# A change to a kernel

A Trainium2 kernel in raw Bass. Each change is traced through the code before it is run; then its result is given, and at the end why.

## The inputs

From the reference program:

~~~python
D_MODEL = 1024
BATCH = 1
SEQ = 512
DEPTH = 2
N_A_LAYERS = DEPTH // 2
N_B_LAYERS = DEPTH - N_A_LAYERS
LRU_WIDTH = D_MODEL * 3 // 2
LRU_BLOCKS = 16
LRU_BLOCK_W = LRU_WIDTH // LRU_BLOCKS
CONV_WIDTH = 4
LRU_C = 8.0
N_Q_HEADS = 16
N_KV_HEADS = 2
GROUP = N_Q_HEADS // N_KV_HEADS
HEAD_DIM = 64
ATT_WIDTH = N_Q_HEADS * HEAD_DIM
WINDOW = 128
BLOCK = 128
EPS = 1e-6
DEPTH_2 = 1
GRID_W = 64
A_HEADS = D_MODEL // (2 * HEAD_DIM)
A_KV_HEADS = A_HEADS // 4
A_WINDOW = 128
A_BLOCK = 128
B_HEADS = D_MODEL // (2 * HEAD_DIM)
B_KH_MAX = 8
B_KW = 16
D_FF = 4 * D_MODEL
A_WIDTH = A_HEADS * HEAD_DIM
A_KV_WIDTH = A_KV_HEADS * HEAD_DIM
B_WIDTH = B_HEADS * HEAD_DIM
IN_WIDTH = A_WIDTH + 2 * A_KV_WIDTH + 3 * B_WIDTH + 2 * D_MODEL
_drawn_inputs = setup_inputs
def setup_inputs(seed=0):
    out = dict(first_inputs(seed))
    for name, value in second_inputs(seed + 1).items():
        if name != "x":
            out[name + "_2"] = value
    return out
def setup_inputs(seed=0):
    import zlib
    import numpy as np
    out = dict(_drawn_inputs(seed))
    spreads = {}
    factors = {'a_norm_g': 5.0,
     'a_gate_r_b': 8.0,
     'a_gate_i_b': 8.0,
     'kv_norm_g': 8.0,
     'k_norm_g': 8.0,
     'b_norm_g': 8.0,
     'q_norm_g': 8.0,
     'sinks': 27.527,
     'norm_mix_2': 8.0,
     'b_gate_2': 200.0,
     'sink_2': 8.0,
     'rpb_2': 43.338,
     'norm_mlp_2': 25.368,
     'norm_final_2': 22.863}
    for name, (base, spread) in spreads.items():
        noise = np.random.default_rng([zlib.crc32(name.encode()), seed]).standard_normal(out[name].shape)
        drawn = base * np.exp(spread * noise) if base else spread * noise
        out[name] = __import__('jax').numpy.asarray(drawn.astype(out[name].dtype))
    for name, factor in factors.items():
        out[name] = (out[name] * factor).astype(out[name].dtype)
    return out
~~~

## The kernel

This version passes the check below. Parts that the changes do not touch are left out, as marked.

~~~python
import concourse.bass as bass
from concourse import mybir
from contextlib import ExitStack
import numpy as np
F = mybir.dt.float32
R = mybir.dt.float32r
ACT = mybir.ActivationFunctionType
ALU = mybir.AluOpType
S = 512
D = 1024
KD = 8
LW = 1536
NBLK = 4
UT = 8
# ... lines 15 to 21 stand in the diff
               ("br", 12), ("bi", 12), ("lam", 12), ("bg", 16), ("gq", 1), ("gk", 1), ("sinks", 16), ("sink2", 8)]:
    PAR[_n] = (PAR_N, PAR_N + _w)
    PAR_N += _w
CST = {}
CST_N = 0
for _n, _w in [("ones", 128), ("qs1", 8), ("qs2", 4), ("eps", 1), ("hind", 2), ("ident", 128), ("perm", 128), ("D1", 256),
               ("D2", 384)]:
    CST[_n] = (CST_N, CST_N + _w)
    CST_N += _w
SL1 = [2.0 ** (-0.5 * (h + 1)) for h in range(16)]
SL2 = [2.0 ** (-1.0 * (h + 1)) for h in range(8)]
HBR, HBI, P4, N4, HBG, NSK, NSK2, GQ8, TMP = 0, 12, 24, 36, 48, 64, 80, 88, 96
class Stream:
    def __init__(self, e):
        self.e, self.had = e, {}
    def wait_ge(self, sem, value):
        if self.had.get(id(sem), 0) < value:
            self.had[id(sem)] = value
            self.e.wait_ge(sem, value)
def merge(lanes):
    heads = []
    for n, lane in enumerate(lanes):
        tick = next(lane, None)
        if tick is not None:
            heads.append((tick, n, lane))
    while heads:
        first = min(heads, key=lambda h: (h[0], h[1]))
        heads.remove(first)
        tick = next(first[2], None)
        if tick is not None:
            heads.append((max(tick, first[0]), first[1], first[2]))
class Chunks:
    def __init__(self):
        self.tiles, self.of, self.bank, self.frees, self.evicted, self.before = [], [], {}, {}, {}, {}
        self.end, self.ring, self.at, self.n_dve, self.n_act, self.user = {}, 7, 0, 0, 0, {}
    def take(self, name):
        b = self.at % self.ring
        self.at = b + 1
        self.bank[name], self.before[name], self.user[b] = b, self.user.get(b), name
    def run(self, name, k0, k1, k):
        for i in range(k0, k1):
# ... lines 63 to 74 stand in the diff
        for name in names:
            self.run(name, 0, ks, k)
        for name in names:
            self.run(name, ks, k, k)
    def one(self, name, k):
        self.take(name)
        self.run(name, 0, k, k)
    def seq(self, names, k, head, ks):
        self.group(names[:head], k, ks)
        for name in names[head:]:
            self.one(name, k)
def gemm_plan():
    ch = Chunks()
    for g in range(4):
        if g == 0:
            for c in range(3):
                ch.take(("conv", c))
            for i in range(0, KD, 2):
                for c in range(3):
                    ch.run(("conv", c), i, i + 2, KD)
        else:
            for c in range(3 * g, 3 * g + 3):
# ... lines 97 to 106 stand in the diff
    for c in range(1, 4):
        ch.one(("bq", c), KD)
    ch.one(("kv", 1), KD)
    ch.ring = 2
    for c in range(4, 16):
        ch.one(("bq", c), KD)
    ch.ring = 3
    ch.group([("wb", j) for j in range(3)], KD, 4)
    ch.ring = 7
    for j in range(3, KD):
        ch.one(("wb", j), KD)
    ch.ring = 3
    ch.group([("z", 4), ("z", 5)], KD, 7)
    for c in (0, 1, 2, 3, 10, 11, 12, 13):
        ch.one(("z", c), KD)
    for c in range(4):
        ch.one(("z", 14 + c), KD)
        if c:
            ch.take(("vt", c - 1))
    ch.one(("z", 6), KD)
    ch.take(("vt", 3))
    for c in (7, 8, 9):
        ch.one(("z", c), KD)
    for j in range(KD):
        ch.one(("z", 18 + j), KD)
        ch.one(("pa", j), 4)
    ch.one(("z", 26), KD)
    ch.one(("z", 27), KD)
    ch.ring = 7
    for j in range(KD):
        ch.one(("pb", j), 4)
        if j < 6:
            ch.one(("z", 28 + j), KD)
# ... lines 140 to 144 left out
def build(nc, xT, wst, par, cst, sel, nbias, out):
    ctx = ExitStack()
    with ctx:
# ... lines 148 to 153 left out
        ch = gemm_plan()
        n_tiles = len(ch.tiles)
        assert n_tiles == wst.shape[0] * UT, (n_tiles, wst.shape)
        end = ch.end
        xt = sb("xt", [128, KD, S])
        raw_t = sb("raw", [128, NRAW, UT * 128])
        wh_t = sb("wh", [128, NHL, UT * 128], R)
        wl_t = sb("wl", [128, NHL, UT * 128], R)
# ... lines 162 to 171 left out
        bank = [ctx.enter_context(nc.psum_tensor(f"ps{i}", [128, 512], F))[:, :] for i in range(8)]
        SB, TB, PV, NB = (3, 4), (5, 6), 7, 7
        ph = ExitStack()
        xsh_t = sb("xsh", [128, 4, S], R, ph)
        xsl_t = sb("xsl", [128, 4, S], R, ph)
# ... lines 177 to 245 left out
        warm_done, tile_done, nb_done, n4_done = sem("warm_done"), sem("tile_done"), sem("nb_done"), sem("n4_done")
# ... lines 247 to 250 left out
        exp_lam, ci_done, xsh_done, th_done, gate_read, a_done, t_done, q2_done, c_done, yh_done = (
            sem(n) for n in ("exp_lam", "ci_done", "xsh_done", "th_done", "gate_read", "a_done", "t_done", "q2_done",
# ... lines 253 to 260 left out
        xsl_done, silu_done, ix_done, c2_done, scan_done, y_done = (
            sem(n) for n in ("xsl_done", "silu_done", "ix_done", "c2_done", "scan_done", "y_done"))
# ... lines 263 to 280 left out
        lo, hi = slice(0, 64), slice(64, 128)
        x_part = [0, 1, 2, 2, 3, 3, 4, 4]
        def blk(n):
            return slice(n * 128, n * 128 + 128)
        A_X = end["silu", 11] + 1
        A_END = end["wa", 7] + 1
        B_X = end["bq", 15] + 1
        B_END = end["wb", 7] + 1
        C_X = end["z", 33] + 1
        C_END = end["wc", 7] + 1
        STARTS = [0, A_END, B_END, C_END]
        DRV_ALL = 8
        ev_at, last = {}, 0.0
        for name in sorted(end, key=lambda n: end[n]):
            if name[0] not in ("gr", "gi"):
                last = max(end[name] + 1.2, last + 0.7, 20.8 if name[0] in ("conv", "silu") else 0.0)
                if name[0] == "conv" and name[1] > 1:
                    last = max(last, ev_at["conv", name[1] - 2] + 4.5)
# ... lines 299 to 301 left out
        def ev_no(name):
            return ch.frees[name][1]
        V_NO = {("v1",): 1, ("va",): 2, ("vt", 0): 3, ("vt", 1): 4, ("vt", 2): 5, ("vt", 3): 6}
        def wait_bank(q, name):
# ... lines 306 to 310 left out
            elif p[0] in ("gr", "gi"):
                q.wait_ge(gate_read, ch.frees[p][1])
            else:
                q.wait_ge(ev_done, ev_no(p))
        def unit_free(q, u):
            q.wait_ge(tile_done, UT * (u - NHL) + UT)
        def raw_there(q, u, half=1):
            if u or half:
                q.wait_ge(raw_in[u % NRAW], 16 * (u // NRAW + 1))
            else:
                q.wait_ge(raw_first, 16)
        D1, D2 = C_("D1"), C_("D2")
        jobs, t_no = [], 0
        for g in range(2):
            for n in range(NBLK):
                k0 = max(0, n - 1)
                for p in range(2):
                    jobs.append(dict(kind="s", g=g, n=n, p=p, k0=k0, nk=n + 1 - k0))
        for n in range(NBLK):
            k0, k1 = max(0, n - 1), min(NBLK, n + 2)
            for p in range(2):
                jobs.append(dict(kind="w", n=n, p=p, k0=k0, nk=k1 - k0))
        for h in range(8):
            jobs.append(dict(kind="n", h=h, p=h % 2, k0=0, nk=2))
        for m, job in enumerate(jobs):
            first = {"s": 0, "w": 16, "n": 24}[job["kind"]]
            job["no"], job["first"], job["t0"] = m, first, t_no
            t_no += job["nk"]
        SETS = {"s": (0, 16, 406.0, 0.655), "w": (16, 24, 602.0, 1.22), "n": (24, 32, 697.0, 1.6)}
        def plan_steps(kind):
            a, z, tick, step = SETS[kind]
            todo = []
            for n in range(a, z + (2 if kind == "s" else 1)):
                sc = [("score", n, i) for i in range(4)] if n < z else []
                tu = [("turn", n - 1, kb) for kb in range(jobs[n - 1]["nk"])] if n > a and n - 1 < z else []
                pr = [("prod", n - 1, kb) for kb in range(jobs[n - 1]["nk"])] if n > a and n - 1 < z else []
                if kind == "s":
                    pr = [("prod", n - 2, kb) for kb in range(jobs[n - 2]["nk"])] if n - 2 >= a else []
                    for s in (pr[0:1], sc[0:2], pr[1:2], tu[0:1], sc[2:4], tu[1:2]):
                        todo.extend(s)
                    continue
                early = pr[0:1] if len(tu) > 3 else []
                todo.extend(sc[0:2] + tu[0:3] + early + tu[3:] + sc[2:] + [x for x in pr if x not in early])
            at = {}
            for what in todo:
                at[what] = tick
                tick += step
            return at
        step_at = {}
        for kind in SETS:
            step_at.update(plan_steps(kind))
        att_end = {k: max(t for w, t in step_at.items() if SETS[k][0] <= w[1] < SETS[k][1]) for k in SETS}
        def p_tile(m, i):
            ring = Pt1 if jobs[m]["kind"] == "s" else Pt2
# ... lines 365 to 373 left out
            if i < 3:
                return ap.rearrange("p (r c) -> p r c", r=8)[:, :, 8 + 16 * i:24 + 16 * i]
            return ap.rearrange("p (r s c) -> p r s c", r=8, s=8)[:, :, 0:8:7, :]
        def grid_inner(ap):
            return ap.rearrange("p (r c) -> p r c", r=8)[:, :, 8:56].rearrange("p r (b c) -> p b r c", b=3)
        def grid_keys(ap):
            return ap.rearrange("p (r b c) -> p b r c", r=8, b=4)
        def key_block(i, kb):
            return (i + kb) if i < 3 else 3 * kb
        def padded(v, n, g, p):
            a = 256 * n + 128 * g + 64 * (1 - p)
            return v[:, a:a + 128]
        def keys(job):
            return slice(job["k0"] * 128, (job["k0"] + job["nk"]) * 128)
        NORM_AT = [17.0, A_END + 7.0, B_END + 7.0, C_END + 7.0, 4000.0]
        X_AT = [-8.0, -5.0, 1.0, 1.5, 8.0, 8.5, 9.0, 9.5]
        SQ_AT = [-2.0, -1.0, 6.0, 7.0, 10.0, 11.0, 12.0, 13.0]
        LATE_U = {1: 4.0, 2: 11.5, 3: 16.0, 4: 20.5}
        HEAD_CHUNKS = [("kv", 0), ("bq", 0), ("bq", 1), ("bq", 2), ("bq", 3), ("bq", 4), ("bq", 5), ("bq", 6), ("bq", 7)]
        HEAD_U = [qu[0]] + [q1[:, c, :] for c in range(8)]
        def head_tick(i):
            return ev_at[HEAD_CHUNKS[i]]
# ... lines 396 to 402 stand in the diff
            g, m = c // 3, c % 3
            return ev_at["silu", c + 3] + 0.3 if g < 3 else root_tick(g) + 3.5 + 3.5 * m
        def y_tick(c):
            done = [step_at["prod", m, jobs[m]["nk"] - 1] for m in (7, 15)]
            return max(ev_at["bq", 8 + c] + 2.4, done[c // 4] + 1.4 + 1.1 * (c % 4))
        last_bank = [bank[n][:, 0:256] for n in (NB, (ch.bank["dn", 1, 7] + 1) % 7)]
        block = ctx.enter_context(nc.Block())
        @block.sync
        def _(e):
            q = Stream(e)
            def weights():
                for u in range(wst.shape[0]):
                    if u == 0:
                        yield -75
                        e.dma_start(raw_t[:, 0, 0:512], wst[0, :, 0:512]).then_inc(raw_first, 16)
                        yield -66
                        e.dma_start(raw_t[:, 0, 512:1024], wst[0, :, 512:1024]).then_inc(raw_in[0], 16)
                        continue
                    yield (-64, -60)[u - 1] if u < NRAW else 8.0 * u - 40.0
                    if u >= NRAW:
                        q.wait_ge(hi_done, u - NRAW + 2)
                        q.wait_ge(lo_done, u - NRAW + 2)
                    e.dma_start(raw_t[:, u % NRAW, :], wst[u, :, :]).then_inc(raw_in[u % NRAW], 16)
            def starts():
# ... lines 427 to 437 left out
                e.dma_start(cstt[:, a:], cst[:, a:]).then_inc(cst2_in, 16)
                yield end["wa", 0]
                q.wait_ge(yl_done, 12)
                e.dma_start(selt[:, :], sel).then_inc(sel_in, 16)
            def biases():
                for h in range(8):
                    yield end["z", 7] if h < 2 else step_at["score", 24 + h - 2, 3] + 1.0
                    if h >= 2:
                        q.wait_ge(bias_done, 4 * (24 + h - 2) + 4)
                    q.wait_ge(tile_done, B_END)
                    e.dma_start(bst[h % 2][:, :, :], nbias[h]).then_inc(bias_in[h % 2], 16)
            def stores():
                yield 5000
                for n, j in enumerate(range(NP, KD)):
                    q.wait_ge(fin_done, n + 1)
                    e.dma_start(out[:, j, :], ot[:, j, :]).then_inc(out_done, 16)
                q.wait_ge(out_done, 16 * KD)
            merge([weights(), starts(), biases(), stores()])
        @block.tensor
        def _(e):
            q = Stream(e)
            def x_ready(s, k):
# ... lines 460 to 475 stand in the diff
                    return yh_t[:, k, :], yl_t[:, k, :]
                if kind == "kv":
                    q.wait_ge(kvh_done, k + 1)
                    q.wait_ge(kvl_done, k + 1)
                    return y2h[:, k, :], y2l[:, k, :]
                if kind == "bq":
                    return x_ready(1, k)
                if kind == "wb":
                    q.wait_ge(y2h_done, k + 1)
                    q.wait_ge(y2l_done, k + 1)
                    return y2h[:, k, :], y2l[:, k, :]
                if kind == "z":
                    return x_ready(2, k)
                if kind == "pa":
                    q.wait_ge(o_done, 8 + 4)
                    q.wait_ge(ol_done, 4)
                    return yah[:, k, :], yal[:, k, :]
                if kind == "pb":
                    q.wait_ge(o_done, 8 + 4 + k + 1)
                    q.wait_ge(ol_done, 4 + k + 1)
                    return ybh[:, k, :], ybl[:, k, :]
                if kind == "wc":
                    q.wait_ge(mh_done, k + 1)
                    q.wait_ge(ml_done, k + 1)
                    return mh[:, k, :], ml[:, k, :]
                if kind == "up":
                    return x_ready(3, k)
                q.wait_ge(fh_done, 16 * name[1] + k + 1)
                q.wait_ge(fl_done, 16 * name[1] + k + 1)
                return fh[:, k, :], fl[:, k, :]
            def gemm():
                for t, (name, k, stop) in enumerate(ch.tiles):
                    yield float(t)
                    u, s = t // UT, t % UT
                    if k == 0:
                        wait_bank(q, name)
                        if name[0] == "wb" and ch.bank[name] == 2:
                            q.wait_ge(qn_done, 9)
                        if name[0] == "pb" and ch.bank[name] > 2:
                            q.wait_ge(ol_done, 8)
# ... lines 516 to 525 stand in the diff
            def norm(s, tick):
                yield tick
                parts = [ssq]
                q.wait_ge(cst_in, 16)
                if s == 0:
                    q.wait_ge(sum_done, 4)
                    q.wait_ge(odd_done, 3)
                    parts = [ssq, rstd]
                else:
                    q.wait_ge(sum_done, 4 + 8 * s)
                q.wait_ge(rstd_done, s)
                if s == 2:
                    q.wait_ge(o_done, 8)
                if s == 3:
                    q.wait_ge(ol_done, 8)
                for i, src in enumerate(parts):
                    done = e.matmul(bank[NB], C_("ones"), src, start=(i == 0), stop=(i == len(parts) - 1))
                done.then_inc(nb_done, 1)
            def last_norm():
                yield ev_at["dn", 1, 6] + 6.0
                q.wait_ge(sum_done, 35)
                q.wait_ge(rstd_done, 4)
                q.wait_ge(ev_done, ev_no(("dn", 1, 1)))
# ... lines 549 to 554 left out
            def warm_up():
                yield -60
                q.wait_ge(zero_in, 1)
                for i in range(3):
                    done = e.matmul(bank[6], ssq[:, 0:128], ssq, start=True, stop=True)
                done.then_inc(warm_done, 1)
            def head_sums():
                for i in range(9):
# ... lines 563 to 569 left out
                    for n in range(NBLK):
                        done = e.matmul(hb[:, 16 * n + 2 * j:16 * n + 2 * j + 2], sq[i % 2][:, blk(n)],
                                        cstt[:, a:a + 2], start=True, stop=True)
                    done.then_inc(hsum_done, 1)
            def head_spread(part_):
# ... lines 575 to 578 left out
                for n in range(NBLK):
                    done = e.transpose(hb[0:m, blk(n)], hs[:, n, 0:m], ident)
                done.then_inc(hturn_done, 1)
                q.wait_ge(sel_in, 16)
                for i in range(len(us)):
# ... lines 584 to 587 left out
                    e.matmul(hb, selt[:, blk(i)], qr, start=True, stop=True).then_inc(spread_done, 1)
# ... lines 589 to 596 left out
            def turn_v(name, src, tick, o):
# ... lines 598 to 601 left out
                for n in range(NBLK):
                    done = e.transpose(o[:, blk(n)], src[:, blk(n)], ident)
                done.then_inc(vturn_done, 1)
            def scores(kind):
                for m in range(*SETS[kind][:2]):
                    job = jobs[m]
                    for i in range(4):
# ... lines 609 to 612 left out
                        if kind == "s":
# ... lines 614 to 618 left out
                            e.matmul(o[:, 0:w], q1[:, 4 * g + i, blk(n)], ke[g][p][:, keys(job)], start=True,
                                     stop=True).then_inc(score_done, 1)
                        elif kind == "w":
# ... lines 622 to 626 left out
                            e.matmul(o[:, 0:w], qa[:, i, blk(n)], kea[:, 2 * (i // 2) + p, keys(job)], start=True,
                                     stop=True).then_inc(score_done, 1)
                        else:
# ... lines 630 to 639 left out
                            e.matmul(o[:, 0:256], qb[:, c, blk(i)], seen, start=True, stop=True).then_inc(score_done, 1)
            def turns(kind):
                for m in range(*SETS[kind][:2]):
                    job = jobs[m]
                    for kb in range(job["nk"]):
# ... lines 645 to 648 left out
                        for i in range(4):
                            q.wait_ge(nrm_done, 4 * m + i + 1)
                            done = e.transpose(bank[TB[t % 2]][:, blk(i)], p_tile(m, i)[0][:, blk(kb)], ident)
                        done.then_inc(turn_done, 1)
            def prods(kind):
                for m in range(*SETS[kind][:2]):
                    job = jobs[m]
                    p = job["p"]
                    r = (lo, hi)[p]
                    for kb in range(job["nk"]):
# ... lines 659 to 671 left out
                        if kind == "s":
                            g = job["g"]
                            done = e.matmul(bank[PV], padded(V1, job["k0"] + kb, g, p), src, start=first and p == 0, stop=final and p == 1)
                        elif kind == "w":
                            for g in range(2):
                                done = e.matmul(bank[PV][:, 256 * g:256 * g + 256], padded(Va, job["k0"] + kb, g, p),
                                                src[:, 256 * g:256 * g + 256], start=first and p == 0 and g == 0,
                                                stop=final and p == 1 and g == 1)
                        else:
                            h = job["h"]
                            for i in range(4):
                                done = e.matmul(grid_block(bank[PV][r, :], i), Vb[:, key_block(i, kb), 64 * h:64 * h + 64],
                                                src[:, blk(i)], start=first and i == 0, stop=final and i == 3)
                        done.then_inc(prod_done, 1)
# ... lines 686 to 690 left out
            for kind in SETS:
# ... lines 692 to 694 left out
        def _(e):
# ... lines 696 to 699 left out
            def weights_high():
                for i in range(2):
                    yield (-9.0, -4.0)[i]
                    raw_there(q, 0, i)
                    e.activation(wh_t[:, 0, 512 * i:512 * i + 512], raw_t[:, 0, 512 * i:512 * i + 512], ACT.Copy).then_inc(hi_done, 1)
                for u in range(1, n_tiles // UT):
# ... lines 706 to 708 left out
                    e.activation(wh_t[:, u % NHL, :], raw_t[:, u % NRAW, :], ACT.Copy).then_inc(hi_done, 1)
# ... lines 710 to 734 left out
            def last_root():
                for i in range(2):
# ... lines 737 to 739 left out
                    c = slice(256 * i, 256 * i + 256)
# ... lines 741 to 746 left out
            def conv(c):
                yield ev_at["conv", c] + 0.8
                q.wait_ge(ev_done, ev_no(("conv", c)))
                q.wait_ge(scan_done, c - 5)
                e.activation(xs[c % 6], ub[c % 2][:, 3:3 + S], ACT.Identity, scale=P_("cw", 36 + c),
                             bias=P_("cb", c)).then_inc(ci_done, 1)
                yield ev_at["conv", c] + 5.0
                q.wait_ge(conv_done[c % 2], 3 * (c // 2) + 3)
                if c >= 4:
                    q.wait_ge(tile_done, end["gi", 3 * ((c - 4) // 3) + 2] + 1)
                e.activation(xsh_t[:, c % 4, :], xs[c % 6], ACT.Copy).then_inc(xsh_done, 1)
# ... lines 758 to 762 left out
            def gate(c):
                yield gate_tick(c)
                q.wait_ge(drv_done, 24)
                q.wait_ge(tile_done, end["gr", c] + 1)
                q.wait_ge(a_done, c)
                q.wait_ge(t_done, c)
                e.activation(trr, bank[ch.bank["gr", c]], ACT.Tanh, scale=0.5, bias=drvc(HBR + c, HBR + c + 1)).then_inc(gate_read, 1)
                q.wait_ge(tile_done, end["gi", c] + 1)
                q.wait_ge(ix_done, c - 1)
                e.activation(tii[c % 2], bank[ch.bank["gi", c]], ACT.Tanh, scale=0.5,
# ... lines 773 to 793 left out
            def splits(s, j):
# ... lines 795 to 801 left out
                q.wait_ge(tile_done, (0, A_X, B_X, C_X)[s])
# ... lines 803 to 836 left out
            def copy_v(n, dst, src, tick):
                yield tick
                q.wait_ge(vturn_done, n)
                q.wait_ge(tile_done, A_END if n == 1 else B_END)
                if n < 3:
                    q.wait_ge(vz_done, n)
                    for g in range(2):
                        done = e.activation(dst[:, 0:1024].rearrange("p (n c) -> p n c", n=NBLK)[:, :, 128 * g + 64:128 * g + 128],
                                            src.rearrange("p (n c) -> p n c", n=NBLK)[:, :, 64 * g:64 * g + 64], ACT.Copy)
                        done.then_inc(vg_done if g == 0 else v_done, 1)
# ... lines 847 to 853 left out
            def y_high(c):
                yield y_tick(c) + 1.0
                q.wait_ge(y2_done, c + 1)
                q.wait_ge(tile_done, end["kv", 1] + 1)
                e.activation(y2h[:, c, :], sgt[:, c, :], ACT.Copy).then_inc(y2h_done, 1)
            def exps(kind):
                for m in range(*SETS[kind][:2]):
# ... lines 861 to 875 left out
            def turn_copies(kind):
                for m in range(*SETS[kind][:2]):
# ... lines 878 to 885 left out
            def outs():
                for m in range(1, 32, 2):
# ... lines 888 to 891 left out
                    if job["kind"] == "s":
                        g, n = job["g"], job["n"]
                        e.activation(q1[:, 4 * g:4 * g + 4, blk(n)], src, ACT.Copy).then_inc(o_done, 1)
                    elif job["kind"] == "w":
                        e.activation(yah[:, :, blk(job["n"])], src, ACT.Copy).then_inc(o_done, 1)
                    else:
                        e.activation(ybh[:, job["h"] // 2, :], bank[PV], ACT.Copy).then_inc(o_done, 1)
            def eighth():
                yield NORM_AT[2] + 8.0
                q.wait_ge(rstd_done, 3)
                q.wait_ge(tile_done, B_END)
# ... lines 903 to 918 left out
            def ups(hf, c):
# ... lines 920 to 925 left out
                q.wait_ge(tile_done, C_END)
                e.activation(f2[c % 2], rl[c % 2], ACT.Square).then_inc(fsq_done, 1)
                q.wait_ge(fsq_done, n + 1)
                if hf:
                    q.wait_ge(tile_done, end["dn", 0, 7] + 1)
                e.activation(fh[:, c, :], f2[c % 2], ACT.Copy).then_inc(fh_done, 1)
            def last_squares():
                for j in range(KD):
                    yield ev_at["dn", 1, j] + 0.5
                    q.wait_ge(sum_done, 27 + j if j < 2 else 28 + j - 1)
                    if j == KD - 1:
                        for i in range(2):
                            c = slice(256 * i, 256 * i + 256)
# ... lines 939 to 958 left out
            lanes += [lane(c) for c in range(12) for lane in (conv, silu, gate, scan)] + [roots(g) for g in range(4)]
            lanes += [splits(s, j) for s in (1, 2, 3) for j in range(KD)]
            lanes += [copy_v(1, V1, bank[TB[1]], ev_at["kv", 1] + 3.5), copy_v(2, Va, bank[TB[1]], ev_at["z", 5] + 3.2)]
            lanes += [copy_v(3 + c, Vb[:, :, blk(c)], bank[ch.bank["vt", c]], ev_at["z", 14 + c] + 3.0) for c in range(4)]
            lanes += [silu_b(c) for c in range(8)] + [y_high(c) for c in range(8)]
            lanes += [lane(kind) for kind in SETS for lane in (exps, turn_copies)]
# ... lines 965 to 967 left out
        def _(e):
            q = Stream(e)
            def weights_low():
                for i in range(2):
                    yield (-8.5, -3.5)[i]
                    q.wait_ge(hi_done, i + 1)
                    e.tensor_tensor(wl_t[:, 0, 512 * i:512 * i + 512], raw_t[:, 0, 512 * i:512 * i + 512],
                                    f32(wh_t[:, 0, 512 * i:512 * i + 512]), ALU.subtract).then_inc(lo_done, 1)
                for u in range(1, n_tiles // UT):
# ... lines 977 to 979 left out
                    e.tensor_tensor(wl_t[:, u % NHL, :], raw_t[:, u % NRAW, :], f32(wh_t[:, u % NHL, :]),
# ... lines 981 to 987 left out
            def first_sums():
                for n, k in enumerate((3, 5, 7)):
# ... lines 990 to 993 left out
            def derive():
                yield -3.0
                q.wait_ge(par_in, 16)
                for o, src in ((HBR, "br"), (HBI, "bi"), (HBG, "bg")):
# ... lines 998 to 1003 left out
                e.tensor_scalar(nl, P_("lam"), -1.0, None, ALU.mult, ALU.bypass).then_inc(drv_done, 1)
                q.wait_ge(drv_done, 6)
                e.tensor_tensor(e_, nl, P_("lam"), ALU.min).then_inc(drv_done, 1)
# ... lines 1007 to 1020 left out
                for n, c in enumerate((13, 11, 9, 7, 5, 3)):
# ... lines 1022 to 1033 left out
            def scaled(name, o, stage):
                q.wait_ge(tile_done, end[name] + 1)
                q.wait_ge(rstd_done, stage + 1)
                e.tensor_tensor(o, bank[ch.bank[name]], rstd, ALU.mult).then_inc(ev_done, 1)
            def conv(c):
                u, x_ = ub[c % 2], xs[c % 6]
                yield ev_at["conv", c]
                q.wait_ge(u0_done, 2)
                q.wait_ge(conv_done[c % 2], 3 * (c // 2))
                scaled(("conv", c), u[:, 3:3 + S], 0)
                for k in range(3):
                    yield ev_at["conv", c] + 2.0 + 1.1 * k
                    q.wait_ge(ci_done, c + 1)
                    q.wait_ge(conv_done[c % 2], 3 * (c // 2) + k)
                    q.wait_ge(ev_done, ev_no(("conv", c)))
                    e.scalar_tensor_tensor(x_, u[:, k:k + S], P_("cw", 12 * k + c), x_, ALU.mult, ALU.add).then_inc(conv_done[c % 2], 1)
                yield max(ev_at["conv", c] + 5.8, ev_at["conv", c + 1] + 0.3 if c % 3 < 2 else 0.0)
                q.wait_ge(xsh_done, c + 1)
                q.wait_ge(conv_done[c % 2], 3 * (c // 2) + 3)
                if c >= 4:
                    q.wait_ge(tile_done, end["gi", 3 * ((c - 4) // 3) + 2] + 1)
                e.tensor_tensor(xsl_t[:, c % 4, :], x_, f32(xsh_t[:, c % 4, :]), ALU.subtract).then_inc(xsl_done, 1)
# ... lines 1056 to 1064 left out
            def gate(c):
                yield gate_tick(c) + 2.0
                q.wait_ge(gate_read, 2 * c + 2)
                q.wait_ge(xsl_done, c + 1)
# ... lines 1069 to 1082 left out
            def add_x(name):
                j = name[-1]
                q.wait_ge(tile_done, end[name] + 1)
# ... lines 1086 to 1100 left out
            def heads():
                for i in range(9):
                    name = HEAD_CHUNKS[i]
                    yield ev_at[name]
                    q.wait_ge(tile_done, A_END)
                    scaled(name, HEAD_U[i], 1)
            def head_norm(part_):
# ... lines 1108 to 1112 left out
                for i, u in enumerate(us):
# ... lines 1114 to 1118 left out
                    if n == 0:
                        yield t0 + 7.6
                        q.wait_ge(qn_done, 1)
                        e.tensor_copy(ke[0][0][lo, :], u[lo, :]).then_inc(ke_done, 1)
                        e.tensor_copy(ke[1][1][hi, :], u[hi, :]).then_inc(ke_done, 1)
                        yield t0 + 9.5
                        q.wait_ge(perm_done, 1)
                        e.tensor_copy(ke[1][0][lo, :], bank[TB[0]][lo, :]).then_inc(ke_done, 1)
                        e.tensor_copy(ke[0][1][hi, :], bank[TB[0]][hi, :]).then_inc(ke_done, 1)
# ... lines 1128 to 1138 left out
            def y_mix(c):
# ... lines 1140 to 1146 left out
                q.wait_ge(tile_done, end["kv", 1] + 1)
                e.tensor_tensor(y2l[:, c, :], sgt[:, c, :], f32(y2h[:, c, :]), ALU.subtract).then_inc(y2l_done, 1)
            def biases(kind):
                for m in range(*SETS[kind][:2]):
                    job = jobs[m]
                    w = 128 * job["nk"]
                    for i in range(4):
# ... lines 1154 to 1183 left out
                        if i % 2:
                            pair = 2 * m + i // 2
                            rd = stat_(m, 3, i - 1, i + 1)
                            if kind == "n":
# ... lines 1188 to 1191 left out
                                continue
# ... lines 1193 to 1207 left out
            def turn_copies(kind):
                for m in range(*SETS[kind][:2]):
# ... lines 1210 to 1217 left out
            def key_a():
                yield ev_at["z", 4]
                q.wait_ge(tile_done, B_END)
# ... lines 1221 to 1224 left out
                e.tensor_copy(kea[lo, 0, :], gu_c[0][lo, :]).then_inc(ka_done, 1)
                e.tensor_copy(kea[hi, 3, :], gu_c[0][hi, :]).then_inc(ka_done, 1)
                yield ev_at["z", 4] + 3.5
                q.wait_ge(perm_done, 2)
                e.tensor_copy(kea[lo, 2, :], bank[TB[0]][lo, :]).then_inc(ka_done, 1)
                e.tensor_copy(kea[hi, 1, :], bank[TB[0]][hi, :]).then_inc(ka_done, 1)
# ... lines 1231 to 1233 left out
            def query_a():
                for c in range(4):
                    name = ("z", c)
                    yield ev_at[name]
                    q.wait_ge(tile_done, end[name] + 1)
                    e.scalar_tensor_tensor(qa[:, c, :], bank[ch.bank[name]], C_("qs2", c), rstd, ALU.mult, ALU.mult).then_inc(ev_done, 1)
            def key_b(c):
                name = ("z", 10 + c)
                yield ev_at[name]
                q.wait_ge(tile_done, end[name] + 1)
# ... lines 1244 to 1246 left out
                e.tensor_tensor(kb_t[lo, 2 * c, :].rearrange("p (b r c) -> p b r c", b=4, r=8), grid_keys(o)[lo], sc[lo],
                                ALU.mult).then_inc(kb_done, 1)
                e.tensor_tensor(kb_t[hi, 2 * c + 1, :].rearrange("p (b r c) -> p b r c", b=4, r=8), grid_keys(o)[hi], sc[hi],
                                ALU.mult).then_inc(ev_done, 1)
            def value_b(c):
# ... lines 1252 to 1254 left out
                q.wait_ge(tile_done, end[name] + 1)
                e.tensor_tensor(th_c[c % 2].rearrange("p (b r c) -> p b r c", b=4, r=8), grid_keys(bank[ch.bank[name]]),
                                grid_keys(rstd), ALU.mult).then_inc(ev_done, 1)
            def query_b(c):
                name = ("z", 6 + c)
                yield ev_at[name]
                q.wait_ge(tile_done, end[name] + 1)
# ... lines 1262 to 1267 left out
            def out_lows():
                for m in range(17, 32, 2):
# ... lines 1270 to 1272 left out
                    if job["kind"] == "w":
                        src = bank[PV].rearrange("p (c t) -> p c t", c=4)
                        e.tensor_tensor(yal[:, :, blk(job["n"])], src, f32(yah[:, :, blk(job["n"])]), ALU.subtract).then_inc(ol_done, 1)
# ... lines 1276 to 1290 left out
            def merge_a():
                for j in range(KD):
                    name = ("pa", j)
                    yield ev_at[name]
                    q.wait_ge(tile_done, end[name] + 1)
# ... lines 1296 to 1298 left out
            def merge_b():
                for j in range(KD):
                    name = ("pb", j)
                    yield ev_at[name]
                    q.wait_ge(tile_done, end[name] + 1)
# ... lines 1304 to 1313 left out
            def ups(hf, c):
# ... lines 1315 to 1317 left out
                q.wait_ge(tile_done, max(end[name] + 1, C_END))
# ... lines 1319 to 1323 left out
                if hf:
                    q.wait_ge(tile_done, end["dn", 0, 7] + 1)
                e.tensor_tensor(fl[:, c, :], f2[c % 2], f32(fh[:, c, :]), ALU.subtract).then_inc(fl_done, 1)
            def downs(hf, j):
# ... lines 1328 to 1330 left out
                if hf and j == KD - 1:
                    name = ("dn", 1, j)
                    q.wait_ge(tile_done, end[name] + 1)
                    for i, done in ((0, half_done), (1, ev_done)):
                        c = slice(256 * i, 256 * i + 256)
                        e.tensor_tensor(xt[:, j, c], bank[ch.bank[name]][:, c], xt[:, j, c], ALU.add).then_inc(done, 1)
                    return
                add_x(("dn", hf, j))
            def finals():
                for n, j in enumerate(range(NP, KD)):
# ... lines 1341 to 1346 left out
            lanes += [lane(c) for c in range(12) for lane in (conv, silu, gate, scan)]
            lanes += [residual(s, j) for s in (1, 2, 3) for j in range(KD)]
            lanes += [lane(c) for c in range(8) for lane in (silu_b, y_mix)]
            lanes += [lane(kind) for kind in SETS for lane in (biases, turn_copies)]
# ... lines 1351 to 1354 left out
        def _(e):
            q = Stream(e)
            def zeros():
                yield -50
                e.memset(ssq, 0.0).then_inc(zero_in, 1)
                for u in ub:
                    e.memset(u[:, 0:3], 0.0).then_inc(u0_done, 1)
                yield end["kv", 0]
                q.wait_ge(tile_done, A_END)
                q.wait_ge(sum_done, 12)
                for g in range(2):
                    for p in range(2):
                        q.wait_ge(zero_done, 2 * g + p)
                        e.memset(ke[g][p][64 * (1 - p):64 * (1 - p) + 64, :], 0.0).then_inc(zero_done, 1)
                q.wait_ge(zero_done, 4)
                e.memset(qr, 0.0).then_inc(zero_done, 1)
                q.wait_ge(zero_done, 5)
                e.memset(V1[:, :], 0.0).then_inc(vz_done, 1)
                yield B_END + 8.0
                q.wait_ge(tile_done, B_END)
                q.wait_ge(sum_done, 20)
                e.memset(Va[:, :], 0.0).then_inc(vz_done, 1)
                q.wait_ge(vz_done, 2)
                for i in range(4):
                    p = i % 2
                    q.wait_ge(zero_done, 5 + i)
                    e.memset(kea[64 * (1 - p):64 * (1 - p) + 64, i, :], 0.0).then_inc(zero_done, 1)
                for h in range(8):
                    p = h % 2
                    q.wait_ge(zero_done, 9 + h)
                    e.memset(kb_t[64 * (1 - p):64 * (1 - p) + 64, h, :], 0.0).then_inc(zero_done, 1)
# ... lines 1386 to 1417 left out
            def normals(kind):
                for m in range(*SETS[kind][:2]):
# ... lines 1420 to 1433 left out
            lanes = [zeros(), first_sums(), finals()] + [sums(s) for s in (1, 2, 3, 4)]
            lanes += [inputs(g) for g in range(4)] + [y_low(c) for c in range(12)] + [normals(kind) for kind in SETS]
            merge(lanes)
def constants():
    c = np.zeros((128, CST_N), np.float32)
    def put(n, v):
        c[:, CST[n][0]:CST[n][1]] = v
    i = np.arange(128)
    put("ident", np.eye(128))
    put("ones", 1.0 / D)
    put("hind", (np.arange(2)[None, :] == i[:, None] // 64) / 64.0)
    put("perm", ((i[:, None] + 64) % 128 == i[None, :]))
    d = i[:, None] + 128 - np.arange(256)[None, :]
    put("D1", np.where((d >= 0) & (d < 128), -d, -BIG))
    d = np.abs(i[:, None] + 128 - np.arange(384)[None, :])
    put("D2", np.where(d <= 128, -d, -BIG))
    put("qs1", np.array([[0.125 / SL1[2 * k + p // 64] for k in range(8)] for p in range(128)]))
    put("qs2", np.array([[0.125 / SL2[2 * k + p // 64] for k in range(4)] for p in range(128)]))
    put("eps", 1e-6)
    return c
def tiles(w):
    k, m = w.shape
    return w.reshape(k // 128, 128, m // 128, 128).transpose(2, 0, 1, 3)
def weight_stream(a):
    order = []
    def add(t):
        order.extend(t.reshape(-1, 128, 128))
    def add_seq(t, head, ks):
        add(t[:head, :ks])
# ... lines 1463 to 1488 stand in the diff
    add(kv[1])
    add(bq[4:])
    add_seq(tiles(a["b_w_out"][0]), 3, 4)
    z = tiles(a["w_in_2"][0])
    add_seq(z[4:6], 2, 7)
    add(z[0:4])
    add(z[10:14])
    add(z[14:18])
    add(z[6:10])
    pa, pb = tiles(a["w_proj_a_2"][0]), tiles(a["w_proj_b_2"][0])
    for j in range(8):
        add(z[18 + j])
        add(pa[j])
    add(z[26:28])
    for j in range(8):
        add(pb[j])
        if j < 6:
            add(z[28 + j])
    add_seq(tiles(a["w_out_2"][0]), 4, 7)
    up, down = tiles(a["w_up_2"][0]), tiles(a["w_down_2"][0])
    for hf in range(2):
        add_seq(up[16 * hf:16 * hf + 16], 2, 7)
        add_seq(down[:, 16 * hf:16 * hf + 16], 4, 13)
    s = np.stack(order)
    return np.ascontiguousarray(s.reshape(-1, UT, 128, 128).transpose(0, 2, 1, 3).reshape(-1, 128, UT * 128))
def params(a):
    p = np.zeros((128, PAR_N), np.float32)
    def put(n, v):
        p[:, PAR[n][0]:PAR[n][1]] = v
    def cols(v):
        return v.reshape(-1, 128).T
    put("a_g", cols(a["a_norm_g"][0]))
    put("kv_g", cols(a["kv_norm_g"]))
    put("b_g", cols(a["b_norm_g"][0]))
# ... lines 1523 to 1533 stand in the diff
    put("sinks", a["sinks"][0][None, :])
    put("sink2", a["sink_2"][0][None, :])
    return p
def neighbour_bias(rpb):
    r, c = np.arange(128) // 16, np.arange(128) % 16
    e_r, e_c = np.arange(128) // 16, np.where(c < 8, c, 48 + c)
    key = np.arange(256)
    kr, kc, kb = key % 128 // 16, key % 16, key // 128
    full = np.full((8, 128, 2, 256), -BIG, np.float32)
    for n, (qr, qc, ck) in enumerate(((r, 8 + c, 16 * kb + kc), (e_r, e_c, 48 * kb + kc))):
        dr, dc = kr[None, :] - qr[:, None] + 7, ck[None, :] - qc[:, None] + 15
        first = np.clip(qc - 8, 0, 48)[:, None]
        seen = (ck[None, :] >= first) & (ck[None, :] < first + 16)
        full[:, :, n, :] = np.where(seen[None], rpb[:, dr, np.clip(dc, 0, 30)], full[:, :, n, :])
    return full
def kernel(**inputs):
    import concourse.bacc as bacc
    from concourse.bass_utils import run_bass_kernel_spmd as run
    a = {k: np.asarray(v) for k, v in inputs.items()}
    i = np.arange(128)
    arrays = {
        "xT": np.ascontiguousarray(a["x"][0].T.reshape(KD, 128, S).transpose(1, 0, 2)),
# ... lines 1556 to 1558 left out
        "sel": np.concatenate([i[:, None] == 2 * c + i[None, :] // 64 for c in range(5)], axis=1).astype(np.float32),
# ... lines 1560 to 1566 left out
    y = np.asarray(r.results[0]["outT"])
    return np.ascontiguousarray(y.transpose(1, 0, 2).reshape(D, S).T)[None]
~~~

## The check

Each version is built for the chip and then run in the instruction-level simulator with its race detector on. The run must end, and the outputs must be finite and agree with the reference within bounds. A version can fail by a data race, a semaphore race, a deadlock, NaN or inf, wrong values, a read of memory that it has not written, or a refusal by the build. The simulator fills memory that was never written with NaN and refuses most reads of bytes that still belong to an earlier tile. The race detector takes semaphore waits and drains, with what follows from them, as order. Queue order serves between TensorE's matmuls and transposes, except in the row-tile case below; on another engine it does not order a compute instruction's write after an earlier compute instruction's read, whatever the distance. It also counts as data races, when nothing orders them, two engines on one PSUM bank and 32-partition quadrant, reads included; two matmuls from different row tiles of one tiling mode into one bank and quadrant; and two Pool instructions in which different Q7 cores both read or both write the same 16 partitions, the cores being counted from each operand's start partition. A wait on an engine's compute instruction covers its earlier compute instructions. Most reads of SBUF or PSUM bytes last written under another tensor's name are refused, padding included.

## Change 1, to the kernel above

~~~diff
--- before.py
+++ after.py
@@ -15,7 +15,8 @@
 NRAW = 3
 NHL = 4
 BIG = 1.0e30
-GATE_TILES = [(0, 0), (1, 0), (0, 1), (1, 1), (2, 1), (1, 2), (2, 2)]
+ORDER = (0, 2, 1)
+CHUNKS = [3 * g + m for g in range(4) for m in ORDER]
 PAR = {}
 PAR_N = 0
 for _n, _w in [("a_g", 8), ("kv_g", 8), ("b_g", 8), ("mix_g", 8), ("mlp_g", 8), ("fin_g", 8), ("cw", 48), ("cb", 12),
@@ -63,12 +64,22 @@
             self.tiles.append((name, i, i == k - 1))
         if k1 == k:
             self.end[name] = len(self.tiles) - 1
-            if name[0] in ("gr", "gi"):
+            self.n_dve += 1
+            self.frees[name] = ("dve", self.n_dve)
+    def gates(self, g):
+        c = 3 * g
+        for n, names in enumerate(([("gr", c), ("gr", c + 1)], [("gi", c), ("gi", c + 1)], [("gr", c + 2), ("gi", c + 2)])):
+            for name in names:
+                self.take(name)
+                self.tiles.append((name, 0, False))
+            for half in range(2 if n == 2 else 1):
+                self.tiles.append((("over", g, n + half), 1, False))
+            for name in names:
+                self.end[name] = len(self.tiles) - 1
+        for m in range(c, c + 3):
+            for kind in ("gr", "gi"):
                 self.n_act += 1
-                self.frees[name] = ("act", self.n_act)
-            else:
-                self.n_dve += 1
-                self.frees[name] = ("dve", self.n_dve)
+                self.frees[kind, m] = ("act", self.n_act)
     def group(self, names, k, ks):
         for name in names:
             self.take(name)
@@ -97,10 +108,7 @@
                 ch.one(("conv", c), KD)
         for c in range(3 * g, 3 * g + 3):
             ch.one(("silu", c), KD)
-        for m in range(3):
-            n = sum(m_ == m for _, m_ in GATE_TILES)
-            ch.one(("gr", 3 * g + m), n)
-            ch.one(("gi", 3 * g + m), n)
+        ch.gates(g)
     ch.seq([("wa", j) for j in range(KD)], 12, 4, 9)
     ch.ring = 3
     ch.group([("kv", 0), ("bq", 0)], KD, 7)
@@ -396,7 +404,7 @@
         HEADS = [(HEAD_U[0:5], bank[PV], 10, head_tick(4) + 5.0), (HEAD_U[5:9], bank[2], 8, head_tick(8) + 5.0)]
         SUMS = {1: "wa", 2: "wb", 3: "wc"}
         def gate_tick(c):
-            return end["gi", c] + 1.2
+            return end["gi", c] + 1.2 + 3.5 * (c % 3 > 0)
         def root_tick(g):
             return gate_tick(3 * g + 2) + 5.0
         def scan_tick(c):
@@ -460,16 +468,32 @@
                 q.wait_ge(xh_done, 8 * s + k + 1)
                 q.wait_ge(xl_done, 8 * s + k + 1)
                 return xgh[:, k, :], xgl[:, k, :]
+            def conv_there(c):
+                q.wait_ge(xsh_done, c + 1)
+                q.wait_ge(xsl_done, c + 1)
+                return xsh_t[:, c % 4, :], xsl_t[:, c % 4, :]
+            def gates_over(g, n, high, low):
+                c = 3 * g
+                if n < 2:
+                    kind = ("gr", "gi")[n]
+                    bits = [(lo, c + 2, (kind, c)), (hi, c + 2, (kind, c + 1))]
+                else:
+                    names = [("gr", c + 2), ("gi", c + 2)]
+                    bits = [(slice(96, 128), c, names[n - 2]), (slice(0, 32), c + 1, names[3 - n])]
+                bits = [(rows, *conv_there(k), bank[ch.bank[name]]) for rows, k, name in bits]
+                for rows, a, b, o in bits:
+                    e.matmul(o, high[rows], a[rows], start=False, stop=False)
+                for rows, a, b, o in bits:
+                    e.matmul(o, high[rows], b[rows], start=False, stop=False)
+                for rows, a, b, o in bits:
+                    done = e.matmul(o, low[rows], a[rows], start=False, stop=(n != 2))
+                done.then_inc(tile_done, 1)
             def moving(name, k):
                 kind = name[0]
                 if kind in ("conv", "silu"):
                     return x_ready(0, k)
                 if kind in ("gr", "gi"):
-                    ks = [a for a, m in GATE_TILES if m == name[1] % 3]
-                    c = 3 * (name[1] // 3) + ks[k]
-                    q.wait_ge(xsh_done, c + 1)
-                    q.wait_ge(xsl_done, c + 1)
-                    return xsh_t[:, c % 4, :], xsl_t[:, c % 4, :]
+                    return conv_there(name[1])
                 if kind == "wa":
                     q.wait_ge(yh_done, k + 1)
                     q.wait_ge(yl_done, k + 1)
@@ -516,10 +540,13 @@
                     if s == 0 or t == 4:
                         q.wait_ge(hi_done, 1 if t == 0 else u + 2)
                         q.wait_ge(lo_done, 1 if t == 0 else u + 2)
+                    high = wh_t[:, u % NHL, blk(s)]
+                    low = wl_t[:, u % NHL, blk(s)]
+                    if name[0] == "over":
+                        gates_over(name[1], name[2], high, low)
+                        continue
                     a, b = moving(name, k)
                     o = bank[ch.bank[name]]
-                    high = wh_t[:, u % NHL, blk(s)]
-                    low = wl_t[:, u % NHL, blk(s)]
                     e.matmul(o, high, a, start=(k == 0), stop=False)
                     e.matmul(o, high, b, start=False, stop=False)
                     e.matmul(o, low, a, start=False, stop=stop).then_inc(tile_done, 1)
@@ -1463,26 +1490,31 @@
         add(t[:head, ks:])
         add(t[head:])
     win = tiles(a["a_w_in"][0])
-    gates = []
-    for n in ("a_gate_r_w", "a_gate_i_w"):
-        full = np.zeros((4, 384, 384), np.float32)
+    conv, gate = win[:12][CHUNKS], win[12:][CHUNKS]
+    full = np.zeros((2, 4, 384, 384), np.float32)
+    for n, name in enumerate(("a_gate_r_w", "a_gate_i_w")):
         for b in range(16):
-            j = b % 4
-            full[b // 4, 96 * j:96 * j + 96, 96 * j:96 * j + 96] = a[n][0, b]
-        gates.append(full)
+            j = slice(96 * (b % 4), 96 * (b % 4) + 96)
+            full[n, b // 4, j, j] = a[name][0, b]
     for g in range(4):
         if g == 0:
             for i in range(0, 8, 2):
-                add(win[:3, i:i + 2])
+                add(conv[:3, i:i + 2])
         else:
-            add(win[3 * g:3 * g + 3])
-        add(win[12 + 3 * g:12 + 3 * g + 3])
-        for m in range(3):
-            for gw in gates:
-                for k, m_ in GATE_TILES:
-                    if m_ == m:
-                        add(gw[g, 128 * k:128 * k + 128, 128 * m:128 * m + 128][None])
-    add_seq(tiles(a["a_w_out"][0]), 4, 9)
+            add(conv[3 * g:3 * g + 3])
+        add(gate[3 * g:3 * g + 3])
+        for n in range(2):
+            f = full[n, g]
+            add(f[None, 0:128, 0:128])
+            add(f[None, 256:384, 256:384])
+            add(np.concatenate([f[128:192, 0:128], f[192:256, 256:384]])[None])
+        add(full[:, g, 128:256, 128:256])
+        for n in range(2):
+            over = np.zeros((1, 128, 128), np.float32)
+            over[0, 96:128] = full[n, g, 96:128, 128:256]
+            over[0, 0:32] = full[1 - n, g, 256:288, 128:256]
+            add(over)
+    add_seq(tiles(a["a_w_out"][0])[:, CHUNKS], 4, 9)
     kv, bq = tiles(a["w_kv"]), tiles(a["b_w_in"][0])
     add_seq(np.stack([kv[0], bq[0]]), 2, 7)
     add(bq[1:4])
@@ -1523,11 +1555,11 @@
     put("mix_g", cols(a["norm_mix_2"][0]))
     put("mlp_g", cols(a["norm_mlp_2"][0]))
     put("fin_g", cols(a["norm_final_2"]))
-    put("cw", cols(a["a_conv_w"][0]))
-    put("cb", cols(a["a_conv_b"][0]))
-    put("br", cols(a["a_gate_r_b"][0]))
-    put("bi", cols(a["a_gate_i_b"][0]))
-    put("lam", cols(a["a_lambda"][0]))
+    put("cw", np.concatenate([cols(t)[:, CHUNKS] for t in a["a_conv_w"][0]], axis=1))
+    put("cb", cols(a["a_conv_b"][0])[:, CHUNKS])
+    put("br", cols(a["a_gate_r_b"][0])[:, CHUNKS])
+    put("bi", cols(a["a_gate_i_b"][0])[:, CHUNKS])
+    put("lam", cols(a["a_lambda"][0])[:, CHUNKS])
     put("bg", cols(a["b_gate_2"][0]))
     put("gq", np.concatenate([a["q_norm_g"][0]] * 2)[:, None])
     put("gk", np.concatenate([a["k_norm_g"]] * 2)[:, None])
~~~

### Trace

1. The hunks in order.
   - `GATE_TILES` goes. `ORDER = (0, 2, 1)` and `CHUNKS` come: slots 3g, 3g+1, 3g+2 hold original chunks 3g, 3g+2, 3g+1.
   - `Chunks.run` now numbers only DVE-evicted chunks. The new `gates(g)` takes six banks and lists 10 tiles, four of them `"over"` tiles.
   - `gemm_plan` calls `ch.gates(g)` in place of the `one` calls.
   - `gate_tick` gains 3.5 for c % 3 > 0.
   - The tensor block gains `conv_there` and `gates_over`: matmuls on partition slices 0:64, 64:128, 96:128 and 0:32. `moving` is simplified.
   - The `gemm` loop sends `"over"` tiles to `gates_over` and skips the normal three matmuls.
   - On the host, `weight_stream` repacks the gate tiles; `win`, `a_w_out` and the parameters are permuted by `CHUNKS`.

2. Tile counts. Before: 14 gate tiles a group (7 + 7). Now: 2 + 1 + 2 + 1 + 2 + 2 = 10. Four groups drop 16 tiles, which is two units of `UT = 8`. The host adds 3 per gate for two gates, then 2, then 2, also 10. The assert on `wst.shape[0] * UT` therefore still holds.

3. Does the stream order match the plan? The plan for g = 0 is gr0, gr1, over0, gi0, gi1, over1, gr2, gi2, over2, over3. The host emits, for n = 0, `f[0:128,0:128]`, `f[256:384,256:384]` and the stacked 64 + 64 rows; the same follows for n = 1; then `full[:, g, 128:256, 128:256]` (gr, gi) and two `over` tiles. They match.

4. Values of the gate products. Blocks are 96 wide, so original chunk 1 overlaps output chunk 0 in rows 128:192 and output chunk 2 in rows 192:256. over0 uses `lo` of slot c+2 into `(kind, c)` and `hi` into `(kind, c + 1)`, which is original chunk 2. Correct. The middle output needs rows 96:128 of chunk 0 and rows 256:288 of chunk 2. Tile n = 2 sends rows 96:128 of slot c to gr and rows 0:32 of slot c+1 to gi; n = 3 swaps the targets, and the host puts `full[1 - n]` in rows 0:32. Correct.

5. Permuted parameters. `cw` was indexed 12k + c; the new concatenation of four `[128, 12]` pieces keeps that layout. `cb`, `br`, `bi`, `lam`, the conv and gate columns of `win`, and the contraction chunks of `a_w_out` use the same permutation. All work between them is per channel apart from the gates. Consistent.

6. `tile_done` counting. A main tile increments once; an over tile increments once, after its sixth matmul. `end` for gr0 and gr1 is over0's index, and for gr2 and gi2 over3's. Does a gate read too early? `q.wait_ge(tile_done, end["gr", c] + 1)` covers the over tile, so no.

7. Bank release. `gates` numbers act frees in the order gr0, gi0, gr1, gi1, gr2, gi2, and `gate(c)` reads gr then gi for each c, so gate_read reaches 1, 2, 3 and so on in that order. In group 0 the takes are conv 0 to 2, silu 3 to 5, gates 6, 0, 1, 2, 3, 4. Conv 3 takes bank 5 (silu 2) and conv 4 takes bank 6 (gr0, gate_read 1). Gate 0 needs over1, listed before conv 3. No cycle appears. In the last group, from take 36, the gates hold 0 to 5, and wa0 takes bank 6.

8. Reuse of `xsh_t`. Slot c % 4 is rewritten at c >= 4 after `end["gi", 3 * ((c - 4) // 3) + 2] + 1`. For c = 6 that is gi2's end, over3, after every read of slot 2. For c = 7 it is gi5's end, which covers slot 3. Closed by that wait in both ACT and DVE.

9. Accumulation. Mains have k = 0, so `start=True`; over matmuls have `start=False`. All write 128 output partitions and 512 columns, so the bits the main set make the over products add. The Trainium skill's PSUM page states this per quadrant and column.

10. Row tiles in over0 and over1. Slices `lo` and `hi` are row tiles at 0 and 64. For over0 `lo` writes only the bank of gr c and `hi` only that of gr c+1: banks 6 and 0 in group 0. over1 writes 1 and 2. No bank sees two row tiles there; the mains use the whole array, another mode.

11. Row tiles in over2 and over3. In group 0, gr2 has bank 3 and gi2 bank 4.
    - over2 issues: rows 96 to bank 3, rows 0 to bank 4, repeated three times (high·a, high·b, low·a). The last is rows 0 to bank 4.
    - over3 issues: rows 96 to bank 4, rows 0 to bank 3, repeated three times.
    
    Thus over2's last matmul, row tile 0 into bank 4, is directly followed by over3's first, row tile 96 into bank 4. Both are 32-row tiles with 128 output partitions, hence one tiling mode and all four quadrants. Bank 3 has the same clash, row tile 96 in over2 and row tile 0 in over3.

12. Does anything order that pair? Over3 passes `if s == 0 or t == 4`, which at most waits on `hi_done` and `lo_done` for weights. `gates_over` waits only on `xsh_done` and `xsl_done` of c and c+1, values already had from the mains and over2. None is a wait on over2's `tile_done`. The Trainium skill's PSUM page says different row tiles must not access one bank at the same time and that software must synchronise them, and the tensor engine page shows differently placed tiles starting about 4 ns apart. Alternating `names[n - 2]` with `names[3 - n]` separates the banks within one over tile only, not across the two tiles. This is a conflict in every group.

13. Other operands. K = 32 slices start at 96 and 0 on both stationary and moving sides, which are allowed row positions. `gate_tick` for c = 0, 1, 2 gives E + 1.2, E + 4.7, E + 8.7, still rising, so ACT order by c holds.

14. Weighing. Numerics, counts and waits close. The remaining fault is the unordered pair of step 11, met in group 0 on every schedule since the two matmuls are neighbours in the queue. The forecast is a data race by PSUM bank conflict between row tiles.

Verdict before the run: it fails with a data race (chance of passing: 7 in 100).

### Result

The version failed with a data race.

~~~text
PsumBankConflict: PSUM bank conflict (core 0): PE WRITE(ps4) and the earlier PE WRITE(ps4) both use PSUM bank 4, partitions 0-31, and nothing orders them: the earlier instruction is PE instruction #185 and engine PE is only synchronized with PE instructions through #125. PSUM collision: two Tensor Engine matmuls from different row tiles (stationary operands at SBUF partitions 0 and 96, tiling mode 32x128) write the same PSUM bank quadrant (partitions 0-127 and 0-127) without ordering. The PE array runs different row tiles of one tiling mode concurrently; on trn2 this is NRT error 1004 (PSUM_COLLISION) at 4 or more fp32 columns per matmul and silently wrong sums at 1-2 columns.
Prior Instruction I-862 :  PE Matmult out=[dt.float32@ps4_set:[[512, 128], [1, 512]]] in=[dt.float32r@xsh_set+512:[[2048, 32], [1, 512]], dt.float32r@wl_set+3072:[[4096, 32], [1, 128]]] start_tensor_calc=False stop_tensor_calc=False tile_size=(32, 128) tile_position=(0, 0)  update:S[tile_done]++1
Current Instruction I-863 :  PE Matmult out=[dt.float32@ps4_set:[[512, 128], [1, 512]]] in=[dt.float32r@xsh_set+196608:[[2048, 32], [1, 512]], dt.float32r@wh_set+396416:[[4096, 32], [1, 128]]] start_tensor_calc=False stop_tensor_calc=False tile_size=(32, 128) tile_position=(96, 0) 
~~~

## Trying a fix

Steps 11 and 12 found this: I-862 (PE #185), `over2`'s last write to `ps4` at (0, 0), and I-863, `over3`'s first at (96, 0), lack the needed order. `over3` must await `over2`'s `tile_done`. Separately, 16 fewer tiles leave `SETS`' absolute ticks late.

~~~diff
--- before.py
+++ after.py
@@ -345,5 +345,5 @@
             job["no"], job["first"], job["t0"] = m, first, t_no
             t_no += job["nk"]
-        SETS = {"s": (0, 16, 406.0, 0.655), "w": (16, 24, 602.0, 1.22), "n": (24, 32, 697.0, 1.6)}
+        SETS = {"s": (0, 16, 390.0, 0.655), "w": (16, 24, 586.0, 1.22), "n": (24, 32, 681.0, 1.6)}
         def plan_steps(kind):
             a, z, tick, step = SETS[kind]
@@ -480,4 +480,6 @@
                 else:
                     names = [("gr", c + 2), ("gi", c + 2)]
+                    if n == 3:
+                        q.wait_ge(tile_done, end["gr", c + 2])
                     bits = [(slice(96, 128), c, names[n - 2]), (slice(0, 32), c + 1, names[3 - n])]
                 bits = [(rows, *conv_there(k), bank[ch.bank[name]]) for rows, k, name in bits]
~~~

`end["gr", c + 2]` is `over3`'s index, so that count means `over2` finished, covering both banks in every group. A hidden deadlock goes too: `pa` 0 now starts at tick 688 and waits for `o_done` 12, while job 23's last product stood near 688.6; `pb` 0 reaches its last tile at 795, job 31's product near 797.8. Subtracting 16 restores the earlier offsets. Absolute ticks in left-out lines remain the main risk. Chance of passing: 83 in 100.

The patched version passed the check.

The pass confirms that one wait cures the conflict in all four groups and that the values agree; the patched version was not run on a chip. It gives up overlap between `over2` and `over3`. The `SETS` shift was not tested alone. "A hidden deadlock goes too" is unproven: the yields of `prods` are left out, so its emission at the `step_at` ticks is likely, not shown.

## Why change 1 failed

The deciding rule is the Trainium skill's, on its PSUM page: two row tiles of one tiling mode may not write one bank and quadrant at once, and software must order them. Queue order does not serve there. Before the change every gate matmul used all 128 rows, so none of them was a row tile.

A chip would meet this fault too: that page records error 1004 at four or more columns, and these write 512.

The trace in hindsight. Steps 11 and 12 decided it and hold. Step 14 closes the waits without setting the shorter tile list against the absolute ticks in `SETS`; no run shows whether that alone would have failed.

The failing run stopped in group 0 and left the bank 3 clash, the later groups and the values of steps 4 and 5 open. The patched version ran to the end: the one wait covers both banks in each group, and the permuted values agree with the reference.

To carry over. When matmuls run as row tiles, list the PSUM bank, the quadrants and the row position of each across tile boundaries. Wherever a bank and quadrant repeats with another row position of the same tiling mode, require an order through a wait that covers the earlier one's completion or an explicit drain between the two, or give the two different banks.
